# A change to a kernel

A Trainium2 kernel in Tile. Each change is traced through the code before it is run; then its result is given, and at the end why.

## The inputs

From the reference program:

~~~python
D_MODEL = 1024
BATCH = 1
SEQ = 512
DEPTH = 1
HEAD_DIM = 64
NSA_HEADS = 8
NSA_KV_GROUPS = 2
NSA_GROUP = NSA_HEADS // NSA_KV_GROUPS
NSA_WIDTH = NSA_HEADS * HEAD_DIM
NSA_KV_WIDTH = NSA_KV_GROUPS * HEAD_DIM
CMP_BLOCK = 32
CMP_STRIDE = 16
CMP_SPAN = CMP_BLOCK // CMP_STRIDE
CMP_HIDDEN = 256
SLC_BLOCK = 64
SLC_RATIO = SLC_BLOCK // CMP_STRIDE
SLC_TOPK = 16
OVERLAP_W = (1, 2, 2, 2, 1)
WINDOW = 512
WIN_QBLOCK = 128
REL_BUCKETS = 32
REL_MAX_DIST = 128
RWKV_HEADS = 8
RWKV_WIDTH = RWKV_HEADS * HEAD_DIM
LORA_W = 64
LORA_A = 64
LORA_G = 128
GN_EPS = 64e-5
D_FF = 2816
CONV_WIDTH = 3
RMS_EPS = 1e-6
NEG_INF = -1e30
FORCE = 1e9
RWKV_SIZES = (RWKV_WIDTH, RWKV_WIDTH, RWKV_WIDTH, LORA_W, LORA_A, LORA_G)
RWKV_IN_WIDTH = sum(RWKV_SIZES)
RWKV_SPLITS = tuple(np.cumsum(RWKV_SIZES)[:-1].tolist())
IN_WIDTH = sum(IN_SIZES)
IN_SPLITS = tuple(np.cumsum(IN_SIZES)[:-1].tolist())
kernel_name = 'hybrid_nsa_rwkv7_convffn'
~~~

The reference program's inputs, by name, type and shape:

~~~text
x: float32 [1, 512, 1024]
attn_norm_g: float32 [1, 1024]
w_in: float32 [1, 1024, 5144]
rel_bias: float32 [32, 8]
q_norm_g: float32 [1, 64]
k_norm_g: float32 [1, 64]
cmp_pe_k: float32 [1, 32, 64]
cmp_w1_k: float32 [1, 2048, 256]
cmp_w2_k: float32 [1, 256, 64]
cmp_pe_v: float32 [1, 32, 64]
cmp_w1_v: float32 [1, 2048, 256]
cmp_w2_v: float32 [1, 256, 64]
rwkv_mu: float32 [1, 1792]
rwkv_w0: float32 [1, 512]
rwkv_w2: float32 [1, 64, 512]
rwkv_a0: float32 [1, 512]
rwkv_a2: float32 [1, 64, 512]
rwkv_g2: float32 [1, 128, 512]
rwkv_k_k: float32 [1, 512]
rwkv_k_a: float32 [1, 512]
rwkv_r_k: float32 [1, 8, 64]
rwkv_ln_g: float32 [1, 512]
rwkv_ln_b: float32 [1, 512]
w_proj_a: float32 [1, 512, 1024]
w_proj_b: float32 [1, 512, 1024]
w_out: float32 [1, 1024, 1024]
ffn_norm_g: float32 [1, 1024]
w_up: float32 [1, 1024, 5632]
conv_w: float32 [1, 3, 5632]
conv_b: float32 [1, 5632]
w_down: float32 [1, 2816, 1024]
~~~

## The kernel

This version passes the check below. Parts that the changes do not touch are left out, as marked.

~~~python
import functools
import itertools
import math
from contextlib import ExitStack
import numpy as np
import concourse.bass as bass
import concourse.tile as tile
from concourse import mybir
from concourse._compat import with_exitstack
F32 = mybir.dt.float32
F32R = mybir.dt.float32r
I32 = mybir.dt.int32
AF = mybir.ActivationFunctionType
ALU = mybir.AluOpType
AX = mybir.AxisListType
PSUM = bass.MemoryType.PSUM
DRAM = bass.MemoryType.DRAM
S = 512
D = 1024
NT = S // 128
KT = D // 128
DH = 64
H = 8
NH2 = H // 2
C = 64
NCH = S // C
DFF = 2816
NF = DFF // 128
NFH = NF // 2
NCMP = 31
NEG = -1e30
NGA = 1
NGB = 7
DECAY = math.exp(-0.5)
O_Q, O_KC, O_VC, O_KS, O_VS, O_KW, O_VW, O_GATE, O_RWKV, O_GA, O_GB = (
    0, 512, 640, 768, 896, 1024, 1152, 1280, 1304, 3096, 4120)
W_SW = O_RWKV - O_KS
ROWS = {}
# ... lines 39 to 44 left out
NROWS = _n
NR0 = ROWS["ffn_norm_g"][0]
DBG = {}
def consts_array():
    p = np.arange(128)
    q = np.arange(128)
    ident = np.eye(128)
    s, t = p[:, None] % C, q[None, :] % C
    mask = np.where(q[None, :] < C, s < t, s <= t)
    ones = (p[:, None] // DH) == (q[None, :] // DH)
    cmask = p[:, None] >= np.arange(32)[None, :] * 16 + 31
    return np.concatenate([ident, mask, ones, cmask], axis=1).astype(np.float32)
def onehot_array():
    def bucket(n):
        m = np.maximum(n, 1).astype(np.float32)
        ratio = np.log(m / np.float32(16)) / np.float32(math.log(8.0))
        large = np.minimum(16 + (ratio * np.float32(16)).astype(np.int32), 31)
        return np.where(n < 16, n, large)
    dist = 255 - np.arange(384)
    oh = np.zeros((33, dist.size), np.float32)
    ok = dist >= 0
    oh[bucket(np.maximum(dist, 0)), np.arange(dist.size)] = ok
    oh[32] = ~ok
    return oh
@with_exitstack
def hybrid_block(ctx: ExitStack, tc: tile.TileContext, A: dict, out: bass.AP):
    nc = tc.nc
    v, sc, te = nc.vector, nc.scalar, nc.tensor
    NWARM = 15
    def dbg(name, ap):
        if name in DBG:
            nc.sync.dma_start(DBG[name], ap)
    x_in = A["x"][0]
    w_in = A["w_in"][0]
    cp = ctx.enter_context(tc.tile_pool(name="const", bufs=1))
    ps = ctx.enter_context(tc.tile_pool(name="psum", bufs=1, space=PSUM))
    hp = ctx.enter_context(tc.tile_pool(name="hT", bufs=1))
    dp = ctx.enter_context(tc.tile_pool(name="dram", bufs=1, space=DRAM))
    wp = ctx.enter_context(tc.tile_pool(name="w", bufs=1))
    def pool(name, side="left"):
        cm = tc.tile_pool(name=name, bufs=1, side=side)
        return cm, cm.__enter__()
    def close(cm):
        cm.__exit__(None, None, None)
    def bank(tag, bufs, shape=(128, 512)):
        return ps.tile(list(shape), F32, name="ps_" + tag, tag=tag, bufs=bufs)
    def mmb():
        return bank("mm", 4)
    def pa():
        return bank("a", 2)
    def pb():
        return bank("b", 2)
    def mm(o, l, r, start, stop):
        te.matmul(o, lhsT=l, rhs=r, start=start, stop=stop)
    def mm_on(o, l, r, stop):
        te.matmul(o, lhsT=l, rhs=r, start=False, stop=stop, skip_group_check=True)
    def act(o, i, f=AF.Copy, **kw):
        sc.activation(o, i, f, **kw)
    def tt(o, a, b, op):
        v.tensor_tensor(o, a, b, op=op)
    def ts(o, a, s1, s2, op0=ALU.mult, op1=ALU.add):
        if s2 is None:
            v.tensor_scalar(o, a, s1, None, op0=op0)
        else:
            v.tensor_scalar(o, a, s1, s2, op0=op0, op1=op1)
    def stt(o, a, s, b, op0=ALU.mult, op1=ALU.add):
        v.scalar_tensor_tensor(o, a, s, b, op0=op0, op1=op1)
    kc = cp.tile([128, 416], F32, name="kc")
    ident, mask, ones, cmask = kc[:, 0:128], kc[:, 128:256], kc[:, 256:384], kc[:, 384:416]
    prm = cp.tile([128, NROWS], F32, name="prm")
    cw = cp.tile([128, 4, 2 * NF], F32, name="cw")
    xp_cm, xp = pool("x")
    xt = xp.tile([128, NT, D], F32, name="xt")
    eps1 = xp.tile([128, 1], F32, name="eps1")
    v.memset(eps1, 1e-6)
    one = xp.tile([128, 1], F32, name="one")
    v.memset(one, 1.0)
    warm = xp.tile([128, 128], F32, name="warm")
    v.memset(warm, 1.0)
    act(one, one, AF.Sqrt)
    pr0 = xp.tile([8, 128], F32, name="pr0")
    for t in range(NT):
        nc.sync.dma_start(xt[:, t], x_in[128 * t:128 * t + 128])
    nc.gpsimd.affine_select(ident, warm, pattern=[[-1, 128]], compare_op=ALU.is_equal, fill=0.0, base=0,
                            channel_multiplier=1)
    sc.dma_start(pr0, A["attn_norm_g"][0].rearrange("(r p) -> r p", p=128))
    pra = xp.tile([NR0, 128], F32, name="pra")
    for name in ("rwkv_mu", "rwkv_w0", "rwkv_a0", "rwkv_k_k", "rwkv_k_a", "rwkv_r_k", "rwkv_ln_g", "rwkv_ln_b"):
        r0, n = ROWS[name]
        src = A[name]
        if name == "rwkv_r_k":
            src = src.rearrange("l h d -> l (h d)")
        nc.gpsimd.dma_start(pra[r0:r0 + n], src[0].rearrange("(r p) -> r p", p=128))
    ang = cp.tile([128, 8], F32, name="ang")
    def col(name, i=0):
        r0, n = ROWS[name]
        return prm[:, r0 + i:r0 + i + 1]
    def cols(name):
        r0, n = ROWS[name]
        return prm[:, r0:r0 + n]
    def rstd(ap, n, eps=1e-6, tag=""):
        p, w = ap.shape
        m, y = (cp.tile([128, 32], F32, name=k, tag=k + tag, bufs=2)[0:p, 0:w] for k in ("rs_m", "rs_y"))
        ts(m, ap, 1.0 / n, eps)
        ts(ap.bitcast(I32), m.bitcast(I32), -0.5, float(0x5f3759df))
        for i in range(3):
            tt(y, ap, ap, ALU.mult)
            stt(y, y, -0.5, m, ALU.mult, ALU.mult)
            stt(ap, y, 1.5, ap, ALU.add, ALU.mult)
    def square_sums(ss, h, xt, t, hf):
        cs = slice(512 * hf, 512 * hf + 512)
        act(h[:, cs], xt[:, t, cs], AF.Square, accum_out=ss[:, t, hf:hf + 1])
    def pair_transposes(gcols, hh, hl, hs, pair):
        cs = slice(256 * pair, 256 * pair + 256)
        pts = [pa(), pa(), pb(), pb()]
        def part(k):
            return pts[k % 4][:, 256 * (k // 4):256 * (k // 4) + 256]
        for j in range(4):
            for k in (j, j + 4):
                for i in range(2):
                    te.transpose(part(k)[:, 128 * i:128 * i + 128], hs[2 * pair + i][:, 128 * k:128 * k + 128], ident)
        for k in range(KT):
            act(hh[:, k, cs], part(k), AF.Copy, scale=gcols[:, k:k + 1])
            stt(hl[:, k, cs], part(k), gcols[:, k:k + 1], hh[:, k, cs].bitcast(F32), ALU.mult, ALU.subtract)
    def norm_tiles(pool_):
        return (cp.tile([128, NT, 2], F32, name="ss", tag="ss"),
                [pool_.tile([128, D], F32, name="h", tag="h", bufs=NT) for _ in range(NT)])
    hh = hp.tile([128, KT, S], F32R, name="hh", tag="hh")
    hl = hp.tile([128, KT, S], F32R, name="hl", tag="hl")
    order = [f for i in range(NFH) for f in (i, NFH + i)]
    QUARTERED = {n: ((0 if n % 2 == 0 else 6 if n < 11 else 2), c)
                 for n, c in zip(range(5, 22), (4, 5, 4, 5, 4, 5, 7, 6, 7, 4, 5, 4, 6, 7, 7, 7, 0))}
    def weight_tiles():
        def cols(w, o, kt=KT, eng=v):
            return w[:, o:o + 128], kt, 128, eng
        def rows(w, o, n, kt=KT, eng=v):
            step = 1024 // n
            for i, k0 in enumerate(range(0, kt, step)):
                kn = min(step, kt - k0)
                yield w[128 * k0:128 * (k0 + kn), o:o + n], kn, n, eng[i] if type(eng) is list else eng
        pool_ = nc.gpsimd
        yield cols(w_in, O_RWKV + 1536, eng=pool_)
        yield cols(w_in, O_RWKV + 1664, eng=pool_)
# ... lines 188 to 191 left out
        yield from rows(w_in, O_Q, 512, eng=[v, pool_, ("spare", pool_), v])
        yield cols(w_in, O_VC)
        yield from rows(w_in, O_KS, 256, eng=[v, ("spare", v)])
        for m in range(NGA):
            yield cols(w_in, O_GA + 128 * m)
        yield from rows(w_in, O_KW, 280, eng=pool_)
# ... lines 198 to 220 left out
    BASE, SPAN = (3, NFH + 2), (1024, 1152)
    WSUM = {j: [dp.tile([512, SPAN[h]], F32, name=f"wsum{j}{h}") for h in range(2)] for j in (2, 3, 4)}
    QUARTER_TILES = {"top": ("B11", "B12"), "mid": (2, "B21"), "low": (4, "B22"), "third": (3,)}
    def up_quarter(name, o, n):
        r, c = 512 * (name[1] == "2"), DFF * (name[2] == "1") + o
        return A["w_up"][0][r:r + 512, c:c + n]
    def quarter(name, f):
        if type(name) is str:
            return up_quarter(name, 128 * f, 128)
        h = f >= NFH
        return WSUM[name][h][:, 128 * (f - BASE[h]):128 * (f - BASE[h]) + 128]
    def sum_pieces():
        for j, x, y in ((3, "B12", "B22"), (2, 3, "B11"), (4, 2, "B21")):
            for h in range(2):
                for r in range(0, 512, 64):
                    a, b = (WSUM[q][h] if type(q) is int else up_quarter(q, 128 * BASE[h], SPAN[h]) for q in (x, y))
                    yield WSUM[j][h][r:r + 64], a[r:r + 64], b[r:r + 64]
        for r in range(0, 128 * NFH, 128):
            a, b = (A["w_down"][0][r:r + 128, 512 * i:512 * i + 512] for i in (1, 0))
            yield down_sum[r:r + 128], a, b
    down_sum = dp.tile([128 * NFH, 512], F32, name="down_sum")
    pieces, adding, event = sum_pieces(), [], itertools.count()
    PACE = {**{i: 1 for i in (*range(8, 26), 37, 39, 41, *range(43, 49), *range(77, 82))},
            **{i: 2 for i in (*range(9, 24, 2), 44, 45, 46, 57)}, **{i: 3 for i in (53, 56)}, **{i: 4 for i in (54, 55)}}
    def pace(load):
        while adding:
            o, x = adding.pop(0)
            nc.gpsimd.dma_start(o, x, accum_op=ALU.add)
        for _ in range(PACE.get(next(event), 0)):
            o, x, y = next(pieces)
            copy = nc.sync.dma_start(o, x)
            tc.add_manual_dep(copy.ins, load.ins.name, mybir.DependencyInfo(
                mybir.DependencyClass.NoSync, mybir.DependencyReason.DATA), reason="order on one engine")
            adding.append((o, y))
    wtiles = weight_tiles()
    loads, ahead, late, behind, spent, slots = [], [], [], [], [], itertools.count()
    def wload():
        nxt = next(wtiles, None)
# ... lines 259 to 261 left out
        else:
            src, kt, n, eng = nxt
            if eng == "ab":
                raw, eng = AB[:, 0].rearrange("p a r t -> p (a r t)").rearrange("p (k n) -> p k n", n=n), None
            elif type(eng) is tuple and eng[:1] in (("top",), ("third",)):
                lent = QUARTERED[eng[1]]
                raw = (right[:, lent[0]:lent[0] + 2].rearrange("p a (k n) -> p (a k) n", n=n) if eng[0] == "top" else
                       right[:, lent[1]].rearrange("p (k n) -> p k n", n=n))
            else:
                raw = wp.tile([128, kt, n], F32, name="raw", tag=f"raw{next(slots) % 3}", bufs=1)
            if type(eng) is tuple and eng[:1] and eng[0] in QUARTER_TILES:
                for i, q in enumerate(QUARTER_TILES[eng[0]]):
                    nc.sync.dma_start(raw[:, 4 * i:4 * i + 4], quarter(q, src).rearrange("(k p) n -> p k n", p=128))
                if eng[0] == "top":
                    nc.gpsimd.dma_start(raw[:, 4:8], raw[:, 0:4], accum_op=ALU.add)
                    eng = "quarters"
            else:
                load = nc.sync.dma_start(raw, src.rearrange("(k p) n -> p k n", p=128))
                pace(load)
            loads.append((raw, kt, n, eng))
    def wsplit():
        if loads and urgent and loads[0][3] != ():
            with tc.high_priority():
                wsplit_()
        else:
            wsplit_()
    urgent = []
    def wsplit_():
        if loads:
            raw, kt, n, eng = loads.pop(0)
            if eng is None:
                ahead.append(raw)
                return
            if eng == "quarters":
                for _ in range(len(QUARTER_TILES) - len(loads)):
                    wload()
                ahead.append(first_quarters(raw, *(loads.pop(0)[0] for _ in range(len(QUARTER_TILES) - 1))))
                return
            if type(eng) is tuple:
# ... lines 301 to 303 left out
            else:
                hi = wp.tile([128, kt, n], F32R, name="whi", tag="whi", bufs=2)
                if late:
                    late.pop()(hi, raw)
                else:
                    act(hi, raw)
                lo = wp.tile([128, kt, n], F32R, name="wlo", tag="wlo", bufs=2)
            low = eng.tensor_tensor(lo, raw, hi.bitcast(F32), op=ALU.subtract)
            if behind:
                tc.add_manual_dep(low.ins, behind.pop().ins.name, mybir.DependencyInfo(
                    mybir.DependencyClass.NoSync, mybir.DependencyReason.DATA), reason="values of the last pair first")
            ahead.append((hi, lo))
    def wnext(kt, n):
        wload()
        if loads and loads[0][3] != ():
            wsplit()
        w = ahead.pop(0)
        assert list((w if type(w) is not tuple else w[0]).shape) == [128, kt, n]
        return w
    _, hs = norm_tiles(xp)
    ssx = xp.tile([128, NT], F32, name="ssx")
# ... lines 325 to 328 left out
    def rstd1(r):
        m, y, z = (xp.tile([128, 1], F32, name=k, tag=k, bufs=2) for k in ("rx_m", "rx_y", "rx_z"))
        act(y, r, AF.Sqrt, scale=1.0 / D, bias=eps1)
        ts(m, r, -0.5 / D, -0.5e-6)
        v.reciprocal(y, y)
        stt(z, y, m, y, ALU.mult, ALU.mult)
        stt(r, z, 1.5, y, ALU.add, ALU.mult)
    omm = cp.tile([128, 14], F32, name="omm")
    w0h, kah, a0h, oma = (cp.tile([128, 4], F32, name=k) for k in ("w0h", "kah", "a0h", "oma"))
    with tc.manual_schedule(engines={getattr(mybir.EngineType, e) for e in ("PE", "Activation", "DVE", "Pool")}):
# ... lines 339 to 341 left out
        hi = wp.tile([128, KT, 128], F32R, name="whi", tag="whi", bufs=2)
        lo = wp.tile([128, KT, 128], F32R, name="wlo", tag="wlo", bufs=2)
        raw = loads.pop(0)[0]
        def turn(t, k):
            te.transpose(pts[k][:, 128 * t:128 * t + 128], hs[t][:, 128 * k:128 * k + 128], ident)
# ... lines 347 to 365 left out
        for i in (slice(0, 4), slice(4, 8)):
            nc.gpsimd.tensor_tensor(lo[:, i], raw[:, i], hi[:, i].bitcast(F32), op=ALU.subtract)
        late.append(nc.gpsimd.tensor_copy)
        wsplit()
        for k in range(KT):
            for t in range(NT - 1 - k // 7, NT):
                turn(t, k)
            act(hh[:, k], pts[k], AF.Copy, scale=ang[:, k:k + 1])
            stt(hl[:, k], pts[k], ang[:, k:k + 1], hh[:, k].bitcast(F32), ALU.mult, ALU.subtract)
        ts(w0h, cols("rwkv_w0"), 0.5, None)
        ts(kah, cols("rwkv_k_a"), 0.5, None)
# ... lines 377 to 388 left out
    def run(g):
        while True:
            try:
                next(g)
            except StopIteration as e:
                return e.value
    def dense_fm_g(xh, xl, kt=KT):
        hi, lo = wnext(kt, 128)
        p = mmb()
        for k in range(kt):
            mm(p, hi[:, k], xh[:, k], k == 0, False)
            mm(p, hi[:, k], xl[:, k], False, False)
            if 4 * k == 3 * kt - 4:
                yield
        for k in range(kt):
            mm(p, lo[:, k], xh[:, k], False, k == kt - 1)
        return p
    def dense_fm(xh, xl, kt=KT):
        return run(dense_fm_g(xh, xl, kt))
# ... lines 408 to 412 left out
    AR = mp.tile([128, NH2, NCH, 2, C], F32, name="AR", tag="AR")
    AB = abp.tile([128, NCH, NH2, 2, 128], F32, name="AB")
    BKT = rp.tile([128, NCH, NH2, 2, DH], F32, name="BKT")
    UV = rp.tile([128, NCH, NH2, 2, DH], F32, name="UV")
    BO = gp.tile([128, 4, S], F32, name="BO", tag="BO")
    PC = rp.tile([128, NH2, NCH], F32, name="PC")
    sg = gp.tile([128, S], F32, name="sg", tag="sg")
    g2 = gp.tile([128, 512], F32, name="g2", tag="g2")
    scanm = tp.tile([128, NCH, C], F32, name="scanm")
    v.memset(scanm, 1.0)
    v.memset(scanm[:, :, 0:1], 0.0)
    wa = tp.tile([128, 512], F32, name="wa")
# ... lines 425 to 427 left out
    def shift_mix(p, m, dst):
        mu = col("rwkv_mu", m)
        act(dst, p, AF.Copy, scale=omm[:, m:m + 1])
        return v.scalar_tensor_tensor(dst[:, 1:], p[:, :-1], mu, dst[:, 1:], op0=ALU.mult, op1=ALU.add)
    def t2(name, bufs=1):
        return tp.tile([128, S], F32, name=name, tag=name, bufs=bufs)
# ... lines 434 to 439 left out
    prb = tp.tile([NROWS - NR0, 128], F32, name="prb")
# ... lines 441 to 451 left out
    cr = tp.tile([88, 2, 128], F32, name="cr")
# ... lines 453 to 456 left out
    def chunks(ap):
        return ap.rearrange("p (c t) -> p c t", t=C)
    def late_params():
        pt = pa()
        te.transpose(pt[:, 0:NROWS - NR0], prb, ident[0:NROWS - NR0, 0:NROWS - NR0])
        v.tensor_copy(prm[:, NR0:NROWS], pt[:, 0:NROWS - NR0])
        ts(qg8, col("q_norm_g"), 0.125, None)
        pt = pa()
        te.transpose(pt[:, 0:88], cr[:, 0], ident[0:88, 0:88])
        te.transpose(pt[:, 88:176], cr[:, 1], ident[0:88, 0:88])
        v.tensor_copy(cw.rearrange("p a f -> p (a f)"), pt[:, 0:176])
    qg8 = cp.tile([128, 1], F32, name="qg8")
    L = {}
    def front(p):
# ... lines 471 to 485 left out
        ep = tp.tile([128, NCH, C + 1], F32, name="ep", tag="ep", bufs=2)
# ... lines 487 to 492 left out
    def norms(p):
        kx = L[p]["kx"]
        kk = t2("kk", 2)
        act(kk, kx, AF.Square, scale=col("rwkv_k_k", p))
        ss = pa()
        mm(ss, ones, kk, True, True)
        rn = t2("rn", 2)
        ts(rn, ss, 1e-24, None, op0=ALU.max)
        act(rn, rn, AF.Ln)
        act(rn, rn, AF.Exp, scale=-0.5)
        L[p].update(kk=kk, rn=rn)
    def receptance(p):
        rx = t2("rx", 2)
        shift_mix(dense_fm(hh, hl), p, rx)
        L[p]["rx"] = rx
    def values_of(p):
        vx = t2("vx")
        mixed = shift_mix(dense_fm(hh, hl), 8 + p, vx)
        if p == NH2 - 1:
            behind.append(mixed)
        L[p]["vx"] = vx
    def values_tok(p):
        vx = L[p]["vx"]
        pt = pb()
        for i in range(4):
            te.transpose(pt[:, 128 * i:128 * i + 128], vx[:, 128 * i:128 * i + 128], ident)
        for r in range(2):
            for cc in range(2):
                act(UV[64 - 64 * r:128 - 64 * r, cc::2, p, r, :],
                    pt[64 * cc:64 * cc + 64].rearrange("p (c r d) -> p c r d", r=2, d=DH)[:, :, r, :])
    def vectors(p):
# ... lines 524 to 528 left out
        bh = tp.tile([128, NCH, 3, C], F32, name="bh", tag="bh")
# ... lines 530 to 583 left out
    spare = sgp.tile([128, 2, 1024], F32R, name="spare", tag="sg0")
    sg1 = sgp.tile([128, 4, S], F32, name="sg1", tag="sg1")
    tp_cm, tp = pool("rinv")
    ABq = [AB.rearrange("p c a r t -> p (c a) r t")[:, :, g, :] for g in range(2)]
    inv = tp.tile([128, 2, 32, 32], F32, name="inv", tag="inv")
# ... lines 589 to 596 left out
    for k in range(31):
        m, n = 31 - k, k + 1
        tm = tp.tile([128, 256], F32, name="Tm", tag="Tm")
# ... lines 600 to 603 left out
    def dense_tok_g(n, xh, xl, kt=KT, halves=False, ends=False):
        banks = [mmb() for _ in range(NT)]
        step = 1024 // n
        tiles = [list(range(k0, min(k0 + step, kt))) for k0 in range(0, kt, step)]
        def split_end(parts):
            qs = slice(128 * NT - 128, 128 * NT)
            banks.append(pb())
            for c0, o in ((0, banks[NT - 1][:, 0:256]), (256, banks[NT][:, 0:256])):
                cs = slice(c0, c0 + 256)
                for part in range(2):
                    for ks, w in parts:
                        for i, k in enumerate(ks):
                            mm(o, xh[:, k, qs], w[part][:, i, cs], c0 > 0 and part == 0 and k == parts[0][0][0],
                               part == 1 and k == kt - 1)
                            if part == 0:
                                mm(o, xl[:, k, qs], w[0][:, i, cs], False, False)
        def passes(parts, ts_):
            for part in range(2):
                for ks, w in parts:
# ... lines 623 to 645 left out
    def dense_tok(*a, **kw):
        return run(dense_tok_g(*a, **kw))
    QK = m2.tile([128, 4096], F32, name="QK", tag="QK")
# ... lines 649 to 651 left out
    vt = m2.tile([128, NT, 2, 128], F32, name="vt")
    gts = m2.tile([128, NT, 24], F32, name="gts")
    qss = m2.tile([128, NT, 8], F32, name="qss")
    kss = m2.tile([128, 2, NT, 2], F32, name="kss")
    KC = m2.tile([128, 2, 2, 32], F32R, name="KC")
    def heads(ap):
        return ap.rearrange("p (h d) -> p h d", d=DH)
    def windows(a, p):
        for g in range(2):
            for r in range(2):
                act(Dc[64 * r:64 * r + 64, a, g, :], p[64 * g:64 * g + 64, r::2])
# ... lines 663 to 676 left out
    vd = dp.tile([8, 16 * 385], F32, name="vd")
# ... lines 678 to 684 left out
    def kv_proj(b, n):
        bkv = yield from dense_tok_g(n, hh, hl)
        for t in range(NT):
            act(kn[:, t, b], bkv[t][:, 0:128])
            for g in range(2):
                act(bkv[t][:, 384:448], bkv[t][:, 64 * g:64 * g + 64], AF.Square, accum_out=kss[:, b, t, g:g + 1])
            act(vt[:, t, b], bkv[t][:, 128:256])
            if b == 1:
                act(gts[:, t], bkv[t][:, 256:280], AF.Tanh, scale=0.5)
        if b == 1:
            norm_keys(1)
    def norm_keys(b):
        rstd(kss[:, b].rearrange("p t h -> p (t h)"), DH)
        for t in range(NT):
            nc.gpsimd.tensor_tensor(heads(kn[:, t, b]), heads(kn[:, t, b]),
                                    kss[:, b, t, :, None].to_broadcast([128, 2, DH]), op=ALU.mult)
    run(kv_proj(0, 256))
    sg0 = sgp.tile([128, 4, S], F32, name="sg0", tag="sg0")
# ... lines 703 to 711 left out
    def half(g, b):
        return slice(64 * g + 32 * b, 64 * g + 32 * b + 32)
    def below(q0):
        ptr = [pa(), pb()]
        for i in range(16):
            for g in range(2):
                o = 32 * (i // 2)
                mm(ptr[g][half(g, 1 - i % 2), o:o + 32], ABq[g][half(g, 0), q0 + i, 32:64], Y1[half(g, 0), q0 + i],
                   True, True)
        for g in range(2):
            for e in range(2):
                act(Y1[half(g, 1), q0 + e:q0 + 16:2],
                    ptr[g][half(g, 1 - e), 0:256].rearrange("p (q s) -> p q s", s=32))
    def left(q0):
        ptr = [pa(), pb()]
        for i in range(16):
            for g in range(2):
                o = 32 * (i // 2)
                mm(ptr[g][half(g, i % 2), o:o + 32], Y1[half(g, 1), q0 + i], ABq[g][half(g, 1), q0 + i, 32:64],
                   True, True)
        for g in range(2):
            for e in range(2):
                act(ABq[g][half(g, 0), q0 + e:q0 + 16:2, 32:64],
                    ptr[g][half(g, e), 0:256].rearrange("p (q t) -> p q t", t=32))
# ... lines 736 to 758 left out
    def compress():
# ... lines 760 to 774 left out
        kcs = cp.tile([32, 2], F32, name="kcs")
# ... lines 776 to 826 left out
    def group_norm(c0, Ys):
        n1 = tp.tile([128, H], F32, name="n1", tag="n1", bufs=2)
# ... lines 829 to 832 left out
        sq = tp.tile([128, H, DH], F32, name="sq", tag="o", bufs=2)
# ... lines 834 to 841 left out
        o = tp.tile([128, NH2, 128], F32, name="o", tag="o", bufs=2)
# ... lines 843 to 869 left out
    BT = ABf[:, 0:H * S].rearrange("p (h n) -> p h n", h=H)
    tb = [ABf[:, S * (H + m):S * (H + m) + S] for m in range(KT)]
    BC = cp.tile([128, 2, 2, 2, 56], F32, name="BC")
    def bias_rows(a):
        o = 127 - 16 * a
        nc.sync.dma_start(BT[16 * a:16 * a + 16, :, 256:512],
                          vd[:, 0:16 * 384].rearrange("h (i m) -> i h m", m=384)[:, :, o:o + 256])
    def bias_compressed():
        nc.gpsimd.memset(BC.rearrange("p j g e n -> p (j g e) n")[:, :, 31:56], NEG)
        for j in range(2):
            src = BT.rearrange("p (g j e) n -> p j g e n", g=2, j=2)[:, j]
            v.tensor_copy(BC[:, j, :, :, 0:15], src[:, :, :, 256:257].to_broadcast([128, 2, 2, 15]))
            v.tensor_copy(BC[:, j, :, :, 15:31], src[:, :, :, 271:512:16])
    fill = fill_chain()
    def hsl(r, n=64):
        return slice(64 * r, 64 * r + n)
    def x_own(c, X, ps_=range(NH2)):
        for p in ps_:
            for r in range(2):
                o = hsl(1 - r)
                mm(X[hsl(r), 64 * p:64 * p + 64], AB[o, c, p, r, 0:64], UV[o, c, p, r, :], p == 0,
                   c == 0 and p == NH2 - 1)
    with tc.manual_schedule(engines={mybir.EngineType.PE, mybir.EngineType.SP}):
        M0 = Ys = gn = None
        X = pb()
        x_own(0, X)
        next(fill, None)
        for c in range(NCH):
            Y = pa()
# ... lines 899 to 905 left out
            Xs = tp.tile([128, NH2, DH], F32, name="Xs", tag="Xs", bufs=2)
            v.tensor_copy(Xs, X[:, 0:256].rearrange("p (a d) -> p a d", d=DH))
            next(fill, None)
            U = pb()
            if c < NCH - 1:
                X = pb()
# ... lines 912 to 919 left out
            if c < NCH - 1:
# ... lines 921 to 924 left out
                M1 = tp.tile([128, NH2, DH], F32, name="M", tag="M", bufs=2)
# ... lines 926 to 936 left out
            if c % 2 == 0:
                Ys = tp.tile([128, H, DH], F32, name="Ys", tag="Ys", bufs=2)
# ... lines 939 to 959 left out
    qst = qk.tile([128, H, S], F32R, name="qst")
    KH = qk.tile([128, 2, 2, S], F32R, name="KH")
    KL = qk.tile([128, 2, 2, S], F32R, name="KL")
    def queries(p):
        pt = pa()
        for t in range(NT):
            te.transpose(pt[:, 128 * t:128 * t + 128], qn[:, t, 128 * p:128 * p + 128], ident)
        for r in range(2):
            i, o = slice(64 * r, 64 * r + 64), slice(64 - 64 * r, 128 - 64 * r)
            act(qst[i, 2 * p + r], pt[i], AF.Copy, scale=qg8[i])
            stt(qst[o, 2 * p + r], pt[i], qg8[i], qst[i, 2 * p + r].bitcast(F32), ALU.mult, ALU.subtract)
    def keys(b):
        pt = pb()
        for t in range(NT):
            te.transpose(pt[:, 128 * t:128 * t + 128], kn[:, t, b], ident)
        for g in range(2):
            i = slice(64 * g, 64 * g + 64)
            act(KH[i, b, g], pt[i], AF.Copy, scale=kg[i])
            stt(KL[i, b, g], pt[i], kg[i], KH[i, b, g].bitcast(F32), ALU.mult, ALU.subtract)
        for g in range(2):
            i, o = slice(64 * g, 64 * g + 64), slice(64 - 64 * g, 128 - 64 * g)
            nc.gpsimd.dma_start(KH[o, b, g], KH[i, b, g])
            nc.gpsimd.dma_start(KL[o, b, g], KL[i, b, g])
    def after(inst, other):
        tc.add_manual_dep(inst.ins, other.ins.name, mybir.DependencyInfo(
            mybir.DependencyClass.NoSync, mybir.DependencyReason.DATA), reason="order on one engine")
    def ob_parts(t, behind=None):
        qs = slice(128 * t, 128 * t + 128)
        act(obT[:, 0, :, qs], BO[:, :, qs])
        low = v.tensor_tensor(obT[:, 1, :, qs], BO[:, :, qs], obT[:, 0, :, qs].bitcast(F32), op=ALU.subtract)
        if behind:
            after(low, behind[-1])
    KTS = {mybir.EngineType.PE}
    with tc.manual_schedule(engines=KTS):
        obT = mp.tile([128, 2, NH2, S], F32R, name="obT", tag="AR")
# ... lines 995 to 1012 left out
    sC2 = gp.tile([128, 512], F32, name="sC2", tag="sg").rearrange("p (a h n) -> p a h n", a=2, n=32)
    at_cm, at = pool("att")
    Vr = at.tile([128, 4, 2, 128], F32, name="Vr")
    sq = gp.tile([128, 384], F32, name="sq", tag="g2")
    sCq, vcr = sq[:, 0:256], sq[:, 256:384].rearrange("p (g d) -> p g d", g=2)
    def replicas(i):
        for q in range(4):
            nc.gpsimd.dma_start(Vr[32 * i:32 * i + 32, q], vt[32 * q:32 * q + 32, 0])
        for g in range(2):
            nc.gpsimd.dma_start(vcr[32 * i:32 * i + 32, g], vcb[64 * g:64 * g + 32, 2 * g])
# ... lines 1023 to 1025 left out
        hi, lo = wnext(kt, 128)
# ... lines 1027 to 1038 left out
    def fillers():
        for m in range(KT):
            if m + NGB < KT:
                act(tb[m + NGB], (yield from dense_steps(hh, hl, KT)), AF.Tanh, scale=0.5)
                yield
            stt(tb[m], tb[m], 1.0, (yield from dense_steps(obT[:, 0], obT[:, 1], NH2)), ALU.add, ALU.mult)
            yield
    fill = fillers()
    def filler(n):
        for _ in range(n):
            next(fill, None)
    oaT = m2.tile([128, 2, NH2, S], F32R, name="oaT", tag="QK")
    ev = [0]
    Ps, PTk, maxima = {}, {}, []
    PTs = hp.tile([128, 8, S], F32, name="PTs", tag="hh")
    Pb = [at.tile([128, 4 * S], F32, name="P0"), gp.tile([128, 4 * S], F32, name="P1", tag="BO")]
    P23 = hp.tile([128, 2, 4 * S], F32, name="P23", tag="hl")
    Pb += [P23[:, 0], P23[:, 1]]
    def evac(pt):
        PT = PTs[:, ev[0] % 8]
        if ev[0] % 2 == 0 or ev[0] in (3, 15, 27):
            act(PT, pt)
        else:
            v.tensor_copy(PT, pt)
        ev[0] += 1
        return PT
    def compressed(qt):
# ... lines 1066 to 1071 left out
        mx = at.tile([128, H], F32, name="mx", tag="mx", bufs=2)
# ... lines 1073 to 1088 left out
    def compressed_t(qt):
        sC = sC2[:, qt % 2]
        if qt == 0:
            v.transpose(sCq, sC.rearrange("p h n -> p (h n)"))
            return
        pt = tb3 if qt == NT - 1 else db[nd[0] % 2] if qt == 2 else pa()
        for j in range(2):
            te.transpose(pt[:, 128 * j:128 * j + 128], sC[:, 4 * j:4 * j + 4].rearrange("p h n -> p (h n)"), ident)
        act(sC.rearrange("p h n -> p (h n)"), pt[:, 0:256])
    def scores(u, n, mid=()):
        qt, g, bs = u
        qs = slice(128 * qt, 128 * qt + 128)
        N = 128 * (qt + 1)
        R = 4 * len(bs)
        P = Pb[units.index(u) % 4][:, 0:R * N].rearrange("p (r n) -> p r n", n=N)
        nm = at.tile([128, 8], F32, name="nm", tag="nm", bufs=2)
        sm = at.tile([128, 8], F32, name="sm", tag="sm", bufs=2)
# ... lines 1106 to 1127 left out
    def scale(u):
        qt, g, bs = u
        P, sm = Ps[u]
        R = 4 * len(bs)
        v.reciprocal(sm[:, 0:R], sm[:, 0:R])
        for x, b in enumerate(bs):
            tt(sm[:, 4 * x:4 * x + 4], sm[:, 4 * x:4 * x + 4], gts[:, qt, 12 * g + 1 + b:12 * g + 12:3], ALU.mult)
        for i in range(R):
            if i % 2 if u in quarters else i % 4 == 3:
                act(P[:, i], P[:, i], AF.Copy, scale=sm[:, i:i + 1])
            else:
                ts(P[:, i], P[:, i], sm[:, i:i + 1], None)
    quarters = {}
    def quarter_turns(u, parts):
        for o in range(512 * parts[0], 512 * parts[-1] + 512, 512):
            v.transpose(quarters[u][:, o:o + 512], Ps[u][0].rearrange("p r n -> p (r n)")[:, o:o + 512])
    Oq = []
    def quarter_values(u):
        qt, g, bs = u
        N = 128 * (qt + 1)
# ... lines 1148 to 1150 left out
        T = quarters[u].rearrange("p (b a r n) -> p b r a n", b=2, a=2, n=N)
        def out(i, r):
            return Oq[i][64 * r:64 * r + 64, 64 * g:64 * g + 64].rearrange("p (a n) -> p a n", a=2)
# ... lines 1154 to 1171 left out
    def turns(u):
        qt, g, bs = u
        P, _ = Ps.pop(u)
        PTk[u] = []
        for x in range(len(bs)):
            for k in range(qt + 1):
                j = len(PTk[u])
                pt = pb() if j < 2 else tb3 if j == 2 else Ob if u == units[0] else db[nd[0] % 2]
                for i in range(4):
                    te.transpose(pt[:, 128 * i:128 * i + 128], P[:, 4 * x + i, 128 * k:128 * k + 128], ident)
                PTk[u].append((bs[x], k, evac(pt)))
    def values(u):
        qt, g, bs = u
        qs = slice(128 * qt, 128 * qt + 128)
        O = Ob[:, 256 * g:256 * g + 256]
        PT = PTk.pop(u)
# ... lines 1188 to 1243 left out
    mpad = me.tile([128, 48], F32, name="mpad")
    v.memset(mpad, 0.0)
    mTl = me.tile([128, KT, S], F32R, name="mTl")
    mTh = mp.tile([128, KT, S], F32R, name="mTh", tag="AR")
    for m in range(KT):
        cs = slice(128 * m, 128 * m + 128)
        pA = dense_fm(oaT[:, 0], oaT[:, 1], 4)
        ta = me.tile([128, S], F32, name="ta", tag="ta", bufs=2)
# ... lines 1252 to 1258 left out
    hh = h2p.tile([128, KT, S], F32R, name="hh2")
    hl = h2p.tile([128, KT, S], F32R, name="hl2")
    hpad = h2p.tile([128, 32], F32, name="hpad")
    v.memset(hpad, 0.0)
    xr_cm, xr = pool("x1", "right")
    x1 = xr.tile([128, NT, D], F32, name="x1")
# ... lines 1265 to 1267 left out
    Wh = hp.tile([128, KT, 512], F32R, name="Wh", tag="hh")
    Wl = hp.tile([128, KT, 512], F32R, name="Wl", tag="hl")
    x1d = dp.tile([2, 128, NT, 512], F32, name="x1d")
    ssr = ntp.tile([128, NT], F32, name="ssr")
    gn2 = cols("ffn_norm_g")
    def add(t, hf, bank_):
        cs = slice(512 * hf, 512 * hf + 512)
        tt(x1[:, t, cs], x1[:, t, cs], bank_, ALU.add)
        square_sums(ss, hs[t], x1, t, hf)
        if hf:
            for half in range(2):
                nc.sync.dma_start(x1d[half, :, t], x1[:, t, 512 * half:512 * half + 512])
    def norm2(pair):
        t = 2 * pair
        r = ssr[:, t:t + 2]
        tt(r, ss[:, t:t + 2, 0], ss[:, t:t + 2, 1], ALU.add)
        rstd(r, D)
        act(hs[t], x1[:, t], AF.Copy, scale=r[:, 0:1])
        ts(hs[t + 1], x1[:, t + 1], r[:, 1:2], None)
# ... lines 1287 to 1313 left out
        tiles = [ahead.pop(0) for _ in range(2)]
# ... lines 1315 to 1332 left out
    close(xr_cm)
    fp_cm, fp = pool("ffn")
    hB = hp.tile([128, 4096], F32, name="hB", tag="hl")
    s4 = hB[:, 0:256 * NFH].rearrange("p (k n) -> p k n", k=NFH)
    tmp = hB[:, 256 * NFH:256 * (NFH + 3)].rearrange("p (k n) -> p k n", k=3)
    split = [fp.tile([128, 2, NFH, 256], F32R, name=f"s{j}", tag=f"s{j}") for j in range(4)]
    right = fp.tile([128, NFH, 512], F32, name="right", tag="right")
    def conv(p, f, c):
        act(c, p, AF.Identity, scale=cw[:, 2, f:f + 1], bias=cw[:, 3, f:f + 1])
        stt(c[:, 1:], p[:, :-1], cw[:, 1, f:f + 1], c[:, 1:])
        stt(c[:, 2:], p[:, :-2], cw[:, 0, f:f + 1], c[:, 2:])
        return c
    TS = hp.tile([128, 2, 4, 2, 256], F32R, name="TS", tag="hh")
    def sum_parts(j, kh):
        if kh:
            return TS[:, 0, j], TS[:, 1, j]
        return split[j][:, 0, NFH - 2:NFH], split[j][:, 1, NFH - 2:NFH]
    def token_sums():
        for kh in range(2):
            def total(o, K, i):
                ks, ns = slice(4 * K + 2 * kh, 4 * K + 2 * kh + 2), slice(256 * i, 256 * i + 256)
                tt(o, hh[:, ks, ns].bitcast(F32), hl[:, ks, ns].bitcast(F32), ALU.add)
            x, y, z, w = [right[:, i].rearrange("p (k n) -> p k n", k=2) for i in range(2, 6)]
            total(x, 0, 1)
            total(y, 1, 1)
            tt(y, y, x, ALU.subtract)
            yield
            total(z, 0, 0)
            tt(x, z, x, ALU.subtract)
            stt(z, y, -1.0, z, ALU.mult, ALU.subtract)
            yield
            total(w, 1, 0)
            stt(w, w, -1.0, z, ALU.mult, ALU.subtract)
            for j, o in enumerate((y, z, x, w)):
                hi, lo = sum_parts(j, kh)
                act(hi, o)
                tt(lo, o, hi.bitcast(F32), ALU.subtract)
                if j % 2:
                    yield
    def moving(j, k):
        if j < 0:
            K, i = {-1: (0, 0), -2: (1, 0), -3: (1, 1)}[j]
            ns = slice(256 * i, 256 * i + 256)
            return hh[:, 4 * K + k, ns], hl[:, 4 * K + k, ns]
        hi, lo = sum_parts(j, k // 2)
        return hi[:, k % 2], lo[:, k % 2]
    def halves(hi, lo, x):
        act(hi, x)
        tt(lo, x, hi.bitcast(F32), ALU.subtract)
    def two_quarters():
        return [wp.tile([128, 2, 4, 128], F32R, name=k, tag=k, bufs=2) for k in ("whi", "wlo")]
    def by_quarter(w):
        return w.rearrange("p (q k) n -> p q k n", q=2)
    def first_quarters(top, mid, low, third):
        hi, lo = two_quarters()
        halves(hi, lo, by_quarter(top))
        return mid, low, third, (hi, lo)
    def quartered():
        mid, low, third, (h0, l0) = ahead.pop(0)
        G, V, W = mmb(), mmb(), pa()[:, 0:256]
        act(V[:, 0:256], kc[:, 0:256], AF.Copy, scale=0.0)
        U = hB[:, 256 * (NFH + 3):256 * (NFH + 5)]
        def product(o, hi, lo, j, start=False):
            his, los = ([w[:, k] if len(w.shape) == 3 else w[:, k // 2, k % 2] for k in range(4)] for w in (hi, lo))
            for k in range(4):
                mh, ml = moving(j, k)
                if start and k == 0:
                    te.matmul(o, lhsT=his[k], rhs=mh, start=True, stop=False, skip_group_check=True)
                else:
                    mm_on(o, his[k], mh, False)
                mm_on(o, his[k], ml, False)
            for k in range(4):
                mm_on(o, los[k], moving(j, k)[0], False)
        more = loads and loads[0][3] == "quarters"
        for _ in range(len(QUARTER_TILES) - 2 if more else 1):
            wload()
        h1, l1 = two_quarters()
# ... lines 1410 to 1430 left out
        product(G[:, 256:512], h2[:, 0], l2[:, 0], -3)
        stt(V, V, -1.0, U, ALU.mult, ALU.subtract)
        return G, V
    def sums(i, lf, rt):
        l0, l1, r0, r1 = lf[:, 0:256], lf[:, 256:512], rt[:, 0:256], rt[:, 256:512]
        s1, s2, s3 = (tmp[:, j] for j in range(3))
        tt(s3, l0, l1, ALU.subtract)
        tt(s1, r1, l1, ALU.subtract)
        stt(s2, s1, -1.0, l0, ALU.mult, ALU.subtract)
        stt(s4[:, i], r0, -1.0, s2, ALU.mult, ALU.subtract)
        for w, x in zip(split, (l0, s1, s2, s3)):
            act(w[:, 0, i], x)
            tt(w[:, 1, i], x, w[:, 0, i].bitcast(F32), ALU.subtract)
    w_down = A["w_down"][0]
    CH = [(0, 2), (2, 2), (4, 2), (6, 2), (8, 1), (9, 2)]
    def places():
        yield from (0, 1, 2, 3)
        while True:
            yield from (0, 1, 2, 4, 5, 3)
    items, fetch = [], []
    for js, last, froms in (((1, 5, 6), (1, 6, 5), ((1, 0, 0), (5, 0, 1), (6, 1, 1))),
                            ((7, 3), (7, 3), ((7, 0, 1), (3, 1, 1))), ((2, 4), (2, 4), ((2, 1, 0),))):
        for c, n in CH:
            items += [(j, c, n) for j in (last if c + n == NFH else js)]
            at = {q[0]: k for k, q in enumerate(items) if q[1] == c}
            last_of = {1: (1, 1), 5: (5, 6), 6: (0, 6), 7: (7, 7), 3: (3, 7), 2: (2, 4)}
            fetch += [(*f, c, n, tuple(at[q] if q else 0 for q in last_of[f[0]])) for f in froms]
    raws, turns3, turn, place, start, users = {}, itertools.count(), places(), [], [], [(-1, -1)] * 6
    def load_next():
        if not start:
            start.append(next(slots) % 3)
            place.append(next(turn))
        i = place[0]
        if not fetch or len(ready) <= users[i][0] or len(summed) <= users[i][1] or (i > 3 and not T2):
            return False
        j, kh, fh, c, n, users[i] = fetch.pop(0)
        place[0] = next(turn)
        if i < 3:
            raw = wp.tile([128, n, 512], F32, name="raw", tag=f"raw{(start[0] + i) % 3}", bufs=1)
        else:
            o = {3: 2048, 4: 0, 5: 1024}[i]
            raw = hA[:, o:o + 512 * n].rearrange("p (k n) -> p k n", k=n)
        r0 = 128 * (NFH * kh + c)
        src = down_sum[r0:r0 + 128 * n] if j == 5 else w_down[r0:r0 + 128 * n, 512 * fh:512 * fh + 512]
        nc.sync.dma_start(raw, src.rearrange("(k p) n -> p k n", p=128))
        raws[j, c] = raw
        return True
    def parts(x, n):
        if next(turns3) % 3 < 2:
            hi = wp.tile([128, n, 512], F32R, name="whi", tag="whi", bufs=2)
            lo = wp.tile([128, n, 512], F32R, name="wlo", tag="wlo", bufs=2)
        else:
            hi, lo = (dn.tile([128, 1024 + p_], F32R, name=k, tag=k)[:, 0:512 * n].rearrange("p (k n) -> p k n", k=n)
                      for k, p_ in (("whi3", 0), ("wlo3", 32)))
        act(hi, x)
        tt(lo, x, hi.bitcast(F32), ALU.subtract)
        return hi, lo
    summed = []
    def difference():
        j, c, n = items[len(summed)]
        x = raws.get((j, c))
        if j == 6:
            t = T2[0][:, c:c + n]
            tt(t, x, raws[5, c], ALU.add)
            x = t
        elif j == 7:
            tt(x, raws[3, c], x, ALU.add)
        elif j == 4:
            t = T2[0][:, c:c + n]
            tt(t, raws[2, c], t, ALU.add)
            x = t
        summed.append(x)
    turnsb = itertools.count()
    def halves_of(hi, lo, x):
        act(hi, x)
        tt(lo, x, hi.bitcast(F32), ALU.subtract)
        return hi, lo
    def operand(j, c, n):
        if j in (1, 5, 6, 7):
            w = split[(1, 5, 6, 7).index(j)]
            return w[:, 0, c:c + n], w[:, 1, c:c + n]
        if j == 2:
            return split[0][:, 0, c:c + n], split[0][:, 1, c:c + n]
        x = s4[:, c:c + n] if j == 3 else right[:, c:c + n, 256:512]
        i = next(turnsb) % 5
        return halves_of(*(Sb[0][:, i, q, 0:256 * n].rearrange("p (k n) -> p k n", k=n) for q in range(2)), x)
    ready, T2, Sb, X1 = [], [], [], []
    def prepare():
        k = len(ready)
        j, c, n = items[k]
        while k != 1 and len(summed) < min(k + 2, len(items)):
            difference()
        ready.append((parts(summed[k], n), operand(j, c, n)))
        if k == 1:
            difference()
    def spare_half(c, n):
        halves_of(split[0][:, 0, c:c + n], split[0][:, 1, c:c + n], right[:, c:c + n, 0:256])
    spent.append(load_next)
    left = None
    tsums, free = token_sums(), hB[:, 256 * (NFH - 3):256 * (NFH - 1)]
    kept = dp.tile([128, 8, 512], F32, name="kept")
    def column(i):
        return right[:, i]
    def buffers(n):
        gate, value = {17: 9, 18: 10, 19: 4, 20: 10, 21: 4}.get(n, NFH - 3 + n % 2), {16: 5, 18: 6, 20: 7}.get(n, NFH - 1)
        return column(gate), free if n % 2 else column(value)
    waiting = []
    for n_, f in enumerate(order):
# ... lines 1539 to 1545 left out
        if n_ == NF - 1:
            hA = hp.tile([128, 4096], F32, name="hA", tag="hh")
            while load_next():
                pass
            prepare()
            while load_next():
                pass
        if n_ % 2 == 0:
            tt(cv, cv, cg, ALU.mult)
            left = cv
        else:
            i = f - NFH
            tt(right[:, i], cv, cg, ALU.mult)
            if NFH - 3 <= i:
                waiting.append((i, left, right[:, i]))
            else:
                sums(i, left, right[:, i])
            if i < 8:
                nc.gpsimd.dma_start(kept[:, i], right[:, i])
    nc.sync.dma_start(right[:, 0:5], kept[:, 0:5])
    close(h2_cm)
    dn_cm, dn = pool("down", "right")
    T2.append(dn.tile([128, NFH, 512], F32, name="T2"))
    BX, BY, BZ = [pa(), pa()], [pb(), pb()], [mmb(), mmb()]
    pbank = {1: BX, 2: BX, 5: BY, 3: BY, 6: BZ, 7: BZ, 4: BZ}
    def add_out(t, hf, x, cs=slice(0, 512), queue=None):
        o = X1[0][:, hf, t, cs]
        tt(o, o, x, ALU.subtract if hf else ALU.add)
        if queue:
            queue.dma_start(out[0][128 * t:128 * t + 128, 512 * hf + cs.start:512 * hf + cs.stop], o)
    def product(k):
        j, c, n = items[k]
        (th, tl), (sh, sl) = ready[k]
        b = pbank[j]
        opens, ends, again = j in (1, 5, 6) and c == 0, c + n == NFH, j in (2, 3, 4, 7)
        tail = k == len(items) - 1
        for i in range(2):
            qs = slice(128 * i, 128 * i + 128)
            pieces = [(b[i], slice(0, 512), opens)]
            if tail and i == 1:
                rest = pb()
                pieces = [(b[i][:, 0:256], slice(0, 256), False), (rest[:, 0:256], slice(256, 512), True)]
            for o, cs, st in pieces:
                go = mm if not again or (tail and cs.start) else lambda o, l, r, start, stop: mm_on(o, l, r, stop)
                for x in range(n):
                    go(o, sh[:, x, qs], th[:, x, cs], st and x == 0, False)
                    go(o, sl[:, x, qs], th[:, x, cs], False, False)
                for x in range(n):
                    go(o, sh[:, x, qs], tl[:, x, cs], False, ends and x == n - 1)
        if not ends:
            return
        if j == 1:
            ev.append(hA[:, 3072:4096].rearrange("p (i n) -> p i n", i=2))
            for i in range(2):
                act(ev[0][:, i], b[i])
        elif j == 6:
            for i in range(2):
                tt(b[i], b[i], ev[0][:, i], ALU.add)
                act(ev[0][:, i], b[i])
            Sb.append(fp.tile([128, 5, 2, 512], F32R, name="Sb", tag="s2"))
        elif j == 5:
            XP = fp.tile([128, 10, 512], F32, name="XP", tag="s1")
            X1.append(XP[:, 0:8].rearrange("p (h t) n -> p h t n", h=2))
            ev.append(XP[:, 8:10])
            for i in range(2):
                act(ev[1][:, i], b[i])
                tt(b[i], b[i], ev[0][:, i], ALU.add)
        elif j == 7:
            for i in range(2):
                add_out(2 + i, 1, b[i], queue=nc.gpsimd)
        elif j == 3:
            for i in range(2):
                add_out(i, 1, b[i], queue=nc.gpsimd)
        elif j == 2:
            for i in range(2):
                add_out(i, 0, b[i], queue=nc.sync)
        else:
            add_out(2, 0, b[0], queue=nc.sync)
            add_out(3, 0, b[1][:, 0:256], slice(0, 256), nc.sync)
            add_out(3, 0, b[1][:, 256:512], slice(256, 512))
            add_out(3, 0, rest[:, 0:256], slice(256, 512), sc)
    ev = []
    AHEAD = 2
    with tc.manual_schedule(engines=KTS | {mybir.EngineType.DVE, mybir.EngineType.Activation}):
        for k in range(len(items)):
            while len(ready) < min(k + 1 + AHEAD, len(items)):
                prepare()
                while load_next():
                    pass
            if k in (4, 6, 8):
                sums(*waiting.pop(0))
                i = k // 2 + 3
                nc.sync.dma_start(right[:, i], kept[:, i])
            if k >= 11:
                j, c, n = items[k - 11]
                if j == 1 and c < CH[-1][0]:
                    spare_half(c, n)
                elif j == 3 and c == CH[0][0]:
                    spare_half(*CH[-1])
            product(k)
            if items[k][0] == 3 and items[k][1] == 0:
                for hf in (1, 0):
                    nc.sync.dma_start(X1[0][:, hf], x1d[hf])
            if items[k][0] == 3 and items[k][1] == CH[2][0]:
                for i in range(2):
                    add_out(2 + i, 1, ev[1][:, i])
    close(dn_cm)
    close(fp_cm)
_INS = ['x', 'attn_norm_g', 'w_in', 'rel_bias', 'q_norm_g', 'k_norm_g', 'cmp_pe_k', 'cmp_w1_k', 'cmp_w2_k',
# ... lines 1655 to 1657 left out
def kernel(**inputs):
# ... lines 1659 to 1665 left out
    for n, a in given.items():
        arrays[f"in_{n}_dram"] = a
        aps[n] = nc.dram_tensor(f"in_{n}_dram", a.shape, mybir.dt.from_np(a.dtype), kind="ExternalInput").ap()
    o = nc.dram_tensor("out_0_dram", (1, S, D), F32, kind="ExternalOutput").ap()
# ... lines 1670 to 1674 left out
~~~

## The check

Each version is built for the chip and then run in the instruction-level simulator with its race detector on. The run must end, and the outputs must be finite and agree with the reference within bounds. A version can fail by a data race, a semaphore race, a deadlock, NaN or inf, wrong values, a read of memory that it has not written, or a refusal by the build. The simulator fills memory that was never written with NaN and refuses most reads of bytes that still belong to an earlier tile. Tile gives a tile its slot at its first write; tiles of one tag take their slots in the order in which the code first writes them, while other ready work may be reordered; a deadlock over slots is found when the kernel is built.

## Change 1, to the kernel above

~~~diff
--- before.py
+++ after.py
@@ -240,8 +240,8 @@
             yield down_sum[r:r + 128], a, b
     down_sum = dp.tile([128 * NFH, 512], F32, name="down_sum")
     pieces, adding, event = sum_pieces(), [], itertools.count()
-    PACE = {**{i: 1 for i in (*range(8, 26), 37, 39, 41, *range(43, 49), *range(77, 82))},
-            **{i: 2 for i in (*range(9, 24, 2), 44, 45, 46, 57)}, **{i: 3 for i in (53, 56)}, **{i: 4 for i in (54, 55)}}
+    PACE = {**{i: 1 for i in (*range(8, 26), 37, 39, 41, *range(43, 49), 57, *range(77, 83))},
+            **{i: 2 for i in (*range(9, 24, 2), 44, 45, 46)}, **{i: 3 for i in (53, 56)}, **{i: 4 for i in (54, 55)}}
     def pace(load):
         while adding:
             o, x = adding.pop(0)
@@ -1491,8 +1491,11 @@
         x = raws.get((j, c))
         if j == 6:
             t = T2[0][:, c:c + n]
-            tt(t, x, raws[5, c], ALU.add)
-            x = t
+            tt(t if c else x, x, raws[5, c], ALU.add)
+            if c:
+                x = t
+            else:
+                nc.gpsimd.dma_start(t, x)
         elif j == 7:
             tt(x, raws[3, c], x, ALU.add)
         elif j == 4:
@@ -1514,15 +1517,13 @@
         x = s4[:, c:c + n] if j == 3 else right[:, c:c + n, 256:512]
         i = next(turnsb) % 5
         return halves_of(*(Sb[0][:, i, q, 0:256 * n].rearrange("p (k n) -> p k n", k=n) for q in range(2)), x)
-    ready, T2, Sb, X1 = [], [], [], []
+    ready, T2, Sb, X1, first = [], [], [], [], []
     def prepare():
         k = len(ready)
         j, c, n = items[k]
-        while k != 1 and len(summed) < min(k + 2, len(items)):
+        while len(summed) < min(k + 2, len(items)):
             difference()
-        ready.append((parts(summed[k], n), operand(j, c, n)))
-        if k == 1:
-            difference()
+        ready.append((parts(summed[k], n), first.pop() if j == 3 and not c else operand(j, c, n)))
     def spare_half(c, n):
         halves_of(split[0][:, 0, c:c + n], split[0][:, 1, c:c + n], right[:, c:c + n, 0:256])
     spent.append(load_next)
@@ -1602,7 +1603,6 @@
             for i in range(2):
                 tt(b[i], b[i], ev[0][:, i], ALU.add)
                 act(ev[0][:, i], b[i])
-            Sb.append(fp.tile([128, 5, 2, 512], F32R, name="Sb", tag="s2"))
         elif j == 5:
             XP = fp.tile([128, 10, 512], F32, name="XP", tag="s1")
             X1.append(XP[:, 0:8].rearrange("p (h t) n -> p h t n", h=2))
@@ -1636,8 +1636,11 @@
                 sums(*waiting.pop(0))
                 i = k // 2 + 3
                 nc.sync.dma_start(right[:, i], kept[:, i])
-            if k >= 11:
-                j, c, n = items[k - 11]
+            if k == 13:
+                Sb.append(fp.tile([128, 5, 2, 512], F32R, name="Sb", tag="s2"))
+                first.append(operand(3, *CH[0]))
+            if k >= 12:
+                j, c, n = items[k - 12]
                 if j == 1 and c < CH[-1][0]:
                     spare_half(c, n)
                 elif j == 3 and c == CH[0][0]:
~~~

### Trace

1. The hunks, in diff order.
- `PACE`: event 57 goes from 2 pieces to 1, and event 82 gains 1. It touches `pieces`, `adding`, `WSUM` and `down_sum` in DRAM.
- `difference()`, j == 6: for c = 0 the sum lands in `x` (a raw tile) and a gpsimd DMA copies it to `T2[0][:, 0:2]`. Other c write `t` as before.
- `prepare()`: the special case `k == 1` goes. The (3, 0) operand comes from a new list `first`.
- `product`, j == 6 end: the `Sb` creation (tag `s2`, pool `fp`) is removed.
- Main loop: at k == 13 `Sb` is created under tag `s2`, and `operand(3, *CH[0])` writes it. The `spare_half` lag goes from 11 to 12.

2. `PACE` count. Before, events 57 and 77 to 81 give 2 + 5 = 7 pieces. After, 57 and 77 to 82 give 1 + 6 = 7. The total is the same, so every piece is still drawn if event 82 occurs. How many events occur depends on `weight_tiles` and `wload`, which are partly left out. Each piece's accumulate is issued by the following `pace` call. This stays open but unproved.

3. The item list, by hand. `CH` has c = 0, 2, 4, 6, 8, 9 and NFH = 11. Group one gives 0:(1,0), 1:(5,0), 2:(6,0), 3:(1,2), 4:(5,2), 5:(6,2), 6:(1,4), 7:(5,4), 8:(6,4), 9:(1,6), 10:(5,6), 11:(6,6), 12:(1,8), 13:(5,8), 14:(6,8). For c = 9 the order `last` = (1, 6, 5) gives 15:(1,9), 16:(6,9), 17:(5,9). Group two starts 18:(7,0), 19:(3,0). Group three is 30:(2,0) to 41:(4,9).

4. `prepare()` at k = 0 and 1. Does the earlier `difference()` meet a missing raw or a missing `T2`? At k = 0, before `T2` exists, `summed` reaches 2: items 0 and 1, with j = 1 and 5, only fetch raws. `load_next` has filled places 0, 1 and 2 with (1,0), (5,0) and (6,0). `prepare` for k = 1 runs in the main loop, after `T2.append`, and item 2 finds `raws[6, 0]` and `raws[5, 0]`. It closes.

5. The in-place sum for (6,0). `tt(x, x, raws[5, c])` is elementwise on VectorE with identical input and output patterns. The DMA from `x` to `t` moves F32 between SBUF tiles, and Tile tracks the read of `x` and the write of `t`. `t` is next touched by `difference` for j = 4, c = 0, which waits on that tracked write.
The place of (6,0) is reused on `users` = (0, 2), that is once `len(summed) > 2`. This now holds after `prepare` for k = 1, before `parts(summed[2])` has been issued. Can the new raw overwrite `x`? Place 2 is a `wp.tile` with a tag, so the new tile gets its slot only when the old one's accessors are finished. The load on the SP queue waits for `parts` of item 2, and that work on ACT and DVE does not need this load. It closes.

6. `spare_half` at lag 12. At k = 12 it writes `split[0][:, :, 0:2]` after product(0), which read those rows. For c = 8, item 12, it runs at k = 24. The last one follows item 19, at k = 31. The first reader of c = 0 is item 30, and of c = 9 item 40. Everything is written before its reader in program order.

7. `Sb` at k == 13. Which tile held tag `s2`? `split` is built with `tag=f"s{j}"` for j in 0 to 3, so `s2` is `split[2]`. `operand` picks `split[(1, 5, 6, 7).index(j)]`, so `split[2]` is the moving-side partner of every j == 6 item. The pool is opened with `bufs=1`, so the tag has one slot.

8. Who still reads `split[2]` at k = 13? Items 14 (6,8) and 16 (6,9). Their `operand` returns views `w[:, 0, c:c + n], w[:, 1, c:c + n]`, and the reads are the PE matmuls in `product(14)` and `product(16)`. Both are issued after the `Sb` writes in program order. In the old code `Sb` was created inside `product(16)` at `ends`, after the last of those matmuls; the removed line carried that order.

9. Does the first write of `Sb` simply wait, and does everything else go on? The first write is `act(hi, x)` in `halves_of`, on ScalarE at k == 13. It needs slot `s2`, so it needs `split[2]` released, so it needs product(16) done on PE. The loop sits in `tc.manual_schedule(engines=KTS | {DVE, Activation})` with `KTS` = {PE}, so PE, DVE and ScalarE keep program order.

10. What does product(16) need? `ready[16]`. `AHEAD` = 2 makes `len(ready)` reach k + 3: at k = 13 items up to 15 are ready, and item 16 is prepared at k = 14. Its `parts` does `act(hi, x)` on ScalarE, after the `Sb` write at k = 13 in ScalarE's order. The Trainium skill's PSUM page states that ScalarE's queue is strict FIFO, so it cannot overtake on the chip either.

11. The cycle is therefore: ScalarE's `Sb` write waits for slot `s2`; the slot waits for product(16) on PE; product(16) waits for `hi` of item 16; that `act` stands behind the `Sb` write on ScalarE. DVE is caught too, since `tt(lo, ...)` of the first operand needs that same `hi`. Could reordering free it? The three engines concerned are the ones held in written order. Could `split[2]` be released early? Its release depends on all accessors, and products 14 and 16 are among them. No printed line breaks the cycle.

12. Remaining place: `first.pop()` for item 19 at k = 17 finds the one entry appended at k = 13, and `next(turnsb)` still starts at 0 there, so the five-slot rotation is unchanged. `s4[:, 0:2]` is written by `sums` long before k = 13. This adds no fault.

13. Weighing: the open `PACE` question of step 2 is at most possible. The slot cycle of steps 7 to 11 holds on every schedule, because it follows from program order on PE and ScalarE and one `s2` slot. The forecast is a deadlock over slot `s2`, found when the kernel is built.

Verdict before the run: it deadlocks (chance of passing: 4 in 100).

### Result

The version deadlocked.

~~~text
DeadlockException: Deadlock detected!
Tile XP_8304 (needed by I-8348, InstDMACopy from kernel.py::1651) is waiting for a slot of tag 's1' of pool 'ffn' (bufs=1); all of that tag's slots are held by s1_5300.
Tile raw_8244 (needed by I-8245, InstDMACopy from kernel.py::1475) is waiting for a slot of tag 'raw2' of pool 'w' (bufs=1); all of that tag's slots are held by raw_8120.
Tile raw_8268 (needed by I-8269, InstDMACopy from kernel.py::1475) is waiting for a slot of tag 'raw1' of pool 'w' (bufs=1); all of that tag's slots are held by raw_8169.
Tile Sb_8220 (needed by I-8221, InstActivation from kernel.py::102) is waiting for a slot of tag 's2' of pool 'ffn' (bufs=1); all of that tag's slots are held by s2_5301.
Tile raw_8375 (needed by I-8376, InstDMACopy from kernel.py::1475) is waiting for a slot of tag 'raw0' of pool 'w' (bufs=1); all of that tag's slots are held by raw_8246.
If the tiles on a line above must be live at the same time, raise bufs= for their tag or give some of them another tag.
  line 1673, in kernel: with tile.TileContext(nc) as tc:
~~~

## Trying a fix

Steps 7 to 11 found it: `Sb_8220` waits for tag `s2`, held by `s2_5301`, `split[2]`, which `product(16)` still reads. The XP and raw lines are likely followers. `Sb` and its first operand belong after item 16's product, ahead of the pop at k = 17.

~~~diff
--- before.py
+++ after.py
@@ -1604,4 +1604,6 @@
                 tt(b[i], b[i], ev[0][:, i], ALU.add)
                 act(ev[0][:, i], b[i])
+            Sb.append(fp.tile([128, 5, 2, 512], F32R, name="Sb", tag="s2"))
+            first.append(operand(3, *CH[0]))
         elif j == 5:
             XP = fp.tile([128, 10, 512], F32, name="XP", tag="s1")
@@ -1637,7 +1639,4 @@
                 i = k // 2 + 3
                 nc.sync.dma_start(right[:, i], kept[:, i])
-            if k == 13:
-                Sb.append(fp.tile([128, 5, 2, 512], F32R, name="Sb", tag="s2"))
-                first.append(operand(3, *CH[0]))
             if k >= 12:
                 j, c, n = items[k - 12]
~~~

All matmuls on `split[2]` now precede the first write of `Sb` in program order, so `s2` can be released. The operand is still written before `parts` of item 19, and `first.pop()` at k = 17 finds it. No tile is added. The risks left are whether a `pace` call follows event 82 in left-out code, and the later release of item 2's raw tile. Neither printed path shows a fault, so a pass is likely. Chance of passing: 83 in 100.

The patched version gave wrong values.

~~~text
output 0 (1, 512, 1024): relative error 1.070e-01 (under 2e-2 is asked for); farthest at (0, 393, 31): 2.4177894592285156 for 3.6661057472229004
~~~

### A second try, on top of the first

The first fault is gone: the build passes and the run ends. A second one that it hid shows, at the point step 2 left open. `sum_pieces` yields 3·2·8 + 11 = 59 pieces, and both `PACE` tables draw 59. Each piece's `accum_op` DMA is issued only by the next `pace` call. With event 82 added, the last piece needs an event 83. Likely the left-out loads end at event 82: the copy of `down_sum[1280:1408]` was made, since the output is finite, but its second half stayed in `adding`. Items (5,9), (6,9) and (4,9) then use a wrong last row block, and the farthest value, token 393, column 31, lies in the quarter that P6 and P4 feed. The last piece must come at event 81; the piece taken from 57 can go to event 76.

~~~diff
--- before.py
+++ after.py
@@ -241,5 +241,5 @@
     down_sum = dp.tile([128 * NFH, 512], F32, name="down_sum")
     pieces, adding, event = sum_pieces(), [], itertools.count()
-    PACE = {**{i: 1 for i in (*range(8, 26), 37, 39, 41, *range(43, 49), 57, *range(77, 83))},
+    PACE = {**{i: 1 for i in (*range(8, 26), 37, 39, 41, *range(43, 49), 57, *range(76, 82))},
             **{i: 2 for i in (*range(9, 24, 2), 44, 45, 46)}, **{i: 3 for i in (53, 56)}, **{i: 4 for i in (54, 55)}}
     def pace(load):
~~~

Events 57 and 76 to 81 still draw seven pieces, so the total stays 59, and the call at event 82 issues the last accumulate as in the passing kernel. The 48 `WSUM` pieces are drawn by event 55, as before. The remaining risk is that the count of left-out events is inferred, and that the wrong values come instead from the copy of item 2 into `T2`, where no printed line shows a fault. Chance of passing: 87 in 100.

The patched version passed the check.

The pass confirms both mends together and, by their order, that the draw at event 82 gave the wrong values; it was not run on a chip. That the loads end at event 82 remains a guess at left-out lines. The patch cures both faults, giving up the `Sb` write at k = 13 and the draw at event 82.

## Why change 1 failed

The rule that stops the build: `split[2]` and `Sb` share tag `s2` in a pool opened with `bufs=1`, so the first write of `Sb` must stand where nothing that the last reader, product(16), needs is still to be written on Activation. Creating `Sb` at the j == 6 end protected this before the change.

The second rule: a piece is whole only when a later `pace` call empties `adding`, since `pace` issues the accumulates of the preceding draw before it draws anew. The copy alone leaves `down_sum` written, so neither NaN nor an unwritten read betrays the missing addition; only the comparison with the reference does. Before the change the last draw was at event 81, and event 82, which drew nothing, still issued its accumulate. Moving the last draw to event 82 likely left no such call; this is inferred, since the loads that count events are partly left out. Keeping the total at 59 does not help; the last draw has to come before the last event.

On a chip. The build stops while the instructions are being ordered, so no program exists and nothing reaches a chip.

The trace in hindsight. Steps 7 to 11 decided the deadlock. One label in step 7 is false: `split[2]` is not the moving-side partner, because `product` passes its view `sh` as `lhsT`, the stationary operand; the slot argument does not rest on this. The queue citation in step 10 was not needed, since written order decides a cycle found at build.

The open point of step 2 was a real second fault: it compared totals and named the following `pace` call, but did not ask whether one follows event 82. Step 13 rated it at most possible, and the wrong values of the first try came from there. The patched version keeps the sum in place for (6,0), its copy into `T2` and the lag of 12, and passes; no run tested any of these alone.

To carry over. When a tile's first write is moved earlier under a single-slot tag inside an in-order schedule, find all accessors of the tile holding that slot and check that none of them, nor anything they need, stands, on an in-order engine, behind the moved write or behind work that waits for it. When work is finished by the next call of a helper, check that a call follows the last piece, not only that the totals agree.
